# A change to a kernel

A Trainium2 kernel in raw Bass. Each change is traced through the code before it is run; then its result is given, and at the end why.

## The inputs

From the reference program:

~~~python
D_MODEL = 1024
BATCH = 1
SEQ = 128
DEPTH = 4
DEC_BATCH = 1
DEC_SEQ = 256
PAST_LEN = 128
GRID_W = 64
N_MIXERS = 4
N_LAYERS_POOL = (DEPTH + 3) // 4
N_LAYERS_SSD = (DEPTH + 2) // 4
N_LAYERS_CONV = (DEPTH + 1) // 4
N_LAYERS_ATTN = DEPTH // 4
N_MOD = 6
EPS = 1e-6
POOL_WINDOWS = (2, 4, 8, 16)
POOL_GROUP = D_MODEL // len(POOL_WINDOWS)
SSD_D_INNER = 2 * D_MODEL
SSD_HEAD_DIM = 64
SSD_HEADS = SSD_D_INNER // SSD_HEAD_DIM
SSD_GROUPS = 8
SSD_STATE = 128
SSD_CONV = 3
SSD_CHUNK = 128
SSD_GN = SSD_GROUPS * SSD_STATE
SSD_CONV_DIM = SSD_D_INNER + 2 * SSD_GN
SSD_IN_DIM = SSD_D_INNER + SSD_CONV_DIM + 2 * SSD_HEADS
CONF_KERNEL = 31
ATTN_HEADS = 8
ATTN_KV_HEADS = 2
ATTN_HEAD_DIM = 128
ROPE_THETA = 10000.0
Q_BLOCK = 128
FFN_DIM = 2816
FFN_CONV = 3
kernel_name = 'hybrid_diffusion_prefix_trunk_step'
~~~

The reference program's inputs, by name, type and shape:

~~~text
x_prompt: float32 [1, 128, 1024]
x_sample: float32 [1, 256, 1024]
state_ssd: float32 [1, 1, 2, 32, 64, 128]
cache_k: float32 [1, 1, 128, 2, 128]
cache_v: float32 [1, 1, 128, 2, 128]
c: float32 [1, 1024]
c_ctx: float32 [1024]
w_mod: float32 [4, 1024, 6144]
b_mod: float32 [4, 6144]
norm_g: float32 [4, 4, 1024]
pool_w: float32 [1, 4, 256, 256]
pool_scale: float32 [1, 1024]
ssd_w_in: float32 [1, 1024, 6208]
ssd_conv_w: float32 [1, 3, 4096]
ssd_conv_b: float32 [1, 4096]
ssd_dt_bias: float32 [1, 2, 32]
ssd_a_log: float32 [1, 2, 32]
ssd_d: float32 [1, 2, 32]
ssd_norm_g: float32 [1, 2048]
ssd_w_out: float32 [1, 2048, 1024]
conf_w_in: float32 [1, 1024, 2048]
conf_b_in: float32 [1, 2048]
conf_dw: float32 [1, 31, 1024]
conf_dw_b: float32 [1, 1024]
conf_ln_g: float32 [1, 1024]
conf_ln_b: float32 [1, 1024]
conf_w_out: float32 [1, 1024, 1024]
conf_b_out: float32 [1, 1024]
attn_w_qkv: float32 [1, 1024, 1536]
attn_q_g: float32 [1, 128]
attn_k_g: float32 [1, 128]
attn_w_o: float32 [1, 1024, 1024]
ffn_w_in: float32 [4, 1024, 5632]
ffn_dw: float32 [4, 3, 5632]
ffn_dw_b: float32 [4, 5632]
ffn_w_out: float32 [4, 2816, 1024]
~~~

## The kernel

This version passes the check below. Parts that the changes do not touch are left out, as marked.

~~~python
from contextlib import ExitStack
import numpy as np
import concourse.bass as bass
from concourse import mybir
F32 = mybir.dt.float32
F32R = mybir.dt.float32r
BF16 = mybir.dt.bfloat16
ALU = mybir.AluOpType
ACT = mybir.ActivationFunctionType
AX = mybir.AxisListType
P = 128
D = 1024
KD = D // P
CTX, LAT = 128, 256
LAT0 = CTX + 1
COLS = CTX + 1 + LAT + 1
AT = [0, LAT0, LAT0 + P]
# ... lines 18 to 20 left out
DEPTH = 4
# ... lines 22 to 27 left out
INNER = 2048
SSD_HEADS, HEAD = 32, 64
GROUPS, STATE = 8, 128
HPG = SSD_HEADS // GROUPS
GW = HPG * HEAD
KI = INNER // P
CONV_TILES = KI + 2 * GROUPS
# ... lines 35 to 40 stand in the diff
CGAP = REACH + CTX + REACH + 1 + LAT + REACH
# ... lines 42 to 49 left out
C_DWB, C_LNG, C_LNB, C_ALL = (C_BIN + k * KD for k in (2, 3, 4, 5))
AH, AKV, AD = 8, 2, 128
REP = AH // AKV
PAST = 128
# ... lines 54 to 58 left out
A_COS, A_SIN, A_PERM, A_G, A_V, A_ALL = 0, LAT, 2 * LAT, 2 * LAT + AD, 2 * LAT + AD + 2, 2 * LAT + AD + 2 + AKV * AD
SLOTS = 4
WIDE = 1024
# ... lines 62 to 74 left out
class Linear:
    def __init__(self, name, chunks, width=WIDE):
        self.name, self.chunks, self.width = name, chunks, width
def plan():
# ... lines 79 to 85 stand in the diff
        if l == 3:
            order += [Linear("qk", QK), Linear("v", 2), Linear("attn_out", KD)]
        order += [Linear(f"ffn_in{l}", FFN_TILES), Linear(f"ffn_out{l}", KF)]
# ... lines 89 to 91 left out
        s.n0, s.conv0 = n, conv
# ... lines 93 to 100 left out
def mod_plan():
    total = 6 * DEPTH
    phases = [list(range(START_VECTORS))]
    while phases[-1][-1] + 1 < total:
        first = phases[-1][-1] + 1
        phases.append(list(range(first, min(first + END_VECTORS, total))))
    slot, uses, before, last, count = [], [], [], {}, {}
# ... lines 108 to 116 left out
def build_trunk(nc, a, out):
    lin, order, owner, dve_at = plan()
    phases, mod_slot, mod_uses, mod_before = mod_plan()
    chunks = len(owner)
    with ExitStack() as ctx:
        def sb(name, shape, dt=F32, stack=ctx):
            return stack.enter_context(nc.sbuf_tensor(name, shape, dt))
        def sem(name):
            return ctx.enter_context(nc.semaphore(name))
        x = sb("x", [P, 3, D])
        h_hi = sb("h_hi", [P, KD, COLS], F32R)
        h_lo = sb("h_lo", [P, KD, COLS], F32R)
# ... lines 129 to 131 left out
        w_hi = sb("w_hi", [P, SLOTS, WIDE], F32R)
        w_lo = sb("w_lo", [P, SLOTS, WIDE], F32R)
        mod_raw = sb("mod_raw", [P, 2, 2 * D])
        gb = sb("gb", [P, 2, D])
        rowc = sb("rowc", [P, D])
        junk = sb("junk", [P, D], BF16)
        ident = sb("ident", [P, P])
        ones = sb("ones", [P, P])
        tri = sb("tri", [P, 2, P])
# ... lines 141 to 183 left out
        with ExitStack() as part:
            zt = sb("zt", [P, KI, COLS], F32, part)
            xbc = sb("xbc", [P, CONV_TILES, COLS], F32, part)
            state0 = sb("state0", [P, 2, 2, GW], F32, part)
# ... lines 188 to 194 stand in the diff
            y_lo = sb("y_lo", [P, KI, COLS], F32R, part)
# ... lines 196 to 206 left out
        with ExitStack() as part:
# ... lines 208 to 218 left out
            row_max = sb("row_max", [P, 2], F32, part)
# ... lines 220 to 225 stand in the diff
        flat_gb = gb[:, :, :].rearrange("p s n -> p (s n)")
        flat_wk = wk[:, :, :].rearrange("p s n -> p (s n)")
# ... lines 228 to 236 stand in the diff
        to_end = flat_stage[:, 512:704].rearrange("p (c h) -> p c h", c=3)
        full_decay = flat_stage[:, 704:896].rearrange("p (c h) -> p c h", c=3)
        state1 = by_dir(flat_stage[:, 896:1408])
        cb_mask = by_dir(flat_stage[:, 1408:1664])
        dt_columns = flat_stage[0:NDT, 1408:1408 + COLS]
# ... lines 242 to 246 left out
        pair = [ctx.enter_context(nc.psum_tensor(f"pair{i}", [P, 1024], F32)) for i in range(4)]
        def bank(i):
            return pair[i // 2][:, i % 2 * 512:(i % 2 + 1) * 512]
# ... lines 250 to 255 left out
        def tile_bank(j):
            return bank((j + 2) % 4)
# ... lines 258 to 267 left out
        w_used = sem("w_used")
        mod_loaded = [sem(f"mod_loaded{i}") for i in range(MOD_SLOTS)]
        mod_used = sem("mod_used")
# ... lines 271 to 284 left out
        weighed = sem("weighed")
# ... lines 286 to 292 left out
        h_lo_dve = sem("h_lo_dve")
# ... lines 294 to 299 left out
        conv_done = sem("conv_done")
# ... lines 301 to 304 left out
        evac = sem("evac")
# ... lines 306 to 308 left out
        dt_pe = sem("dt_pe")
        dt_act = sem("dt_act")
# ... lines 311 to 320 stand in the diff
        s_xend = sem("s_xend")
        s_cs = sem("s_cs")
        s_state = sem("s_state")
        s_taken = sem("s_taken")
        s_y = sem("s_y")
# ... lines 326 to 331 stand in the diff
        y_hi_ready = sem("y_hi_ready")
# ... lines 333 to 379 left out
        att_lo = sem("att_lo")
# ... lines 381 to 387 stand in the diff
            return s.width if s.name.startswith("conf") else s.width // 2
        def event(t, c):
            return 3 * t + c
# ... lines 391 to 395 left out
        def wait_out(engine, t, c):
            if c < 2:
                engine.wait_ge(out_done, 2 * t + c + 1)
            else:
                engine.wait_ge(w_used, lin[OUT[t]].n0 + lin[OUT[t]].chunks)
        def steps():
            for g in range(GROUPS):
# ... lines 403 to 408 stand in the diff
            return [(0, 1), (0,), (1,)][c]
# ... lines 410 to 415 left out
        def end_pieces(t):
            return range(first_piece(t + 1), first_piece(t + 1) + MOD_PIECES * len(phases[t + 1])) if t < 7 else range(0)
# ... lines 418 to 435 left out
            def did(self, ins):
                ins.then_inc(self.sem, 1)
                self.n += 1
                return self.n
            def wait(self, n=None):
                self.engine.wait_ge(self.sem, self.n if n is None else n)
        @block.sync
        def _(sp):
# ... lines 444 to 450 left out
            def load_to(n):
                while done[0] < n:
                    m = done[0]
                    s = owner[m]
                    if m >= SLOTS:
                        sp.wait_ge(w_low_pool, m - SLOTS + 1)
                        sp.wait_ge(w_low_dve, dve_at[m - SLOTS])
                    sp.dma_start(raw[:, m % SLOTS, 0:s.width], a[s.name][m - s.n0]).then_inc(w_loaded[m % SLOTS], 16)
                    done[0] += 1
# ... lines 460 to 495 left out
            sp.wait_ge(rows_ready, 3)
# ... lines 497 to 515 stand in the diff
                sp.wait_ge(s_out, 3 * GROUPS)
            def g_read(i):
                return (MOD_BYTES * (i + 1) - 1) // (8 * COLS)
            for n, s in enumerate(order[1:], 1):
# ... lines 520 to 526 left out
                elif s.name.startswith("ffn_out"):
                    l = int(s.name[-1])
                    t = 2 * l + 1
                    for k in range(s.chunks):
                        load_to(s.n0 + k + 1)
                        if t < 7:
# ... lines 533 to 535 left out
                            for i in range(6):
                                if k == min(g_read(i) + 7, KF - 1):
                                    sp.wait_ge(w_used, s.n0 + g_read(i) + 1)
                                    load_ends(t, 2 + i)
# ... lines 540 to 548 stand in the diff
                    sp.wait_ge(w_used, s.n0 + 6)
                    load_ends(2, 2, 7)
                    load_to(s.n0 + 15)
                    sp.wait_ge(y_lo_ready, KI)
                    load_ends(2, 4, 5, 6)
                    load_to(s.n0 + s.chunks)
                    sp.wait_ge(w_used, s.n0 + 11)
                    load_ends(2, 3, 8)
                    load_to(order[n + 1].n0 + SLOTS)
                    load_ends(2, *range(MOD_SLOTS, 12))
                elif s.name == "conf_in":
# ... lines 560 to 595 left out
        def _(pool):
            done = [0]
            def low_to(n):
                while done[0] < min(n, chunks):
                    m = done[0]
                    w = low_split(owner[m])
                    pool.wait_ge(w_rounded, m + 1)
                    pool.tensor_tensor(w_lo[:, m % SLOTS, 0:w], raw[:, m % SLOTS, 0:w],
                                       w_hi[:, m % SLOTS, 0:w].bitcast(F32), ALU.subtract).then_inc(w_low_pool, 1)
                    done[0] += 1
# ... lines 606 to 626 left out
            for d in range(2):
                sign = -1 if d else 1
# ... lines 629 to 635 stand in the diff
                        pool.wait_ge(s_state, u)
                    for d in state_dirs(c):
                        h0 = d * SSD_HEADS + g * HPG
                        ins = pool.tensor_tensor(x_end[:, d, :].rearrange("p (h q) -> p h q", h=HPG), xt,
# ... lines 640 to 642 left out
                    if u >= SCAN_SLOTS:
                        pool.wait_ge(s_y, u - SCAN_SLOTS + 1)
                    for d in range(2):
                        h0 = d * SSD_HEADS + g * HPG
                        pool.tensor_tensor(x_dt[u % SCAN_SLOTS][:, d, :].rearrange("p (h q) -> p h q", h=HPG), xt,
# ... lines 648 to 655 stand in the diff
                                [P, HPG, P]), ALU.mult).then_inc(s_cs, 1)
# ... lines 657 to 664 stand in the diff
                        pool.tensor_tensor(ssd_sum, ssd_sq[:, 0, :], ssd_sq[:, 1, :], ALU.add).then_inc(y_sq_added, 1)
                    elif m:
                        pool.wait_ge(y_sq_added, m - 1)
                        pool.tensor_tensor(ssd_sum, ssd_sum, ssd_sq[:, m % 4, :], ALU.add).then_inc(y_sq_added, 1)
# ... lines 669 to 695 left out
            def rope_pool():
                n0 = lin["qk"].n0
                pool.wait_ge(attn_loaded, 32)
                for i, t in enumerate(QK_ORDER):
                    low_to(n0 + i + 5)
                    pool.wait_ge(qk_normed, i + 1)
                    to = q_turned[:, t, :] if t < AH else k_all[:, t - AH, PAST:]
                    pool.tensor_tensor(to, qkv[:, t, LAT0:LAT0 + LAT], attn_tab[:, A_COS:A_COS + LAT],
                                       ALU.mult).then_inc(qk_cos, 1)
            low_to(lin["pool"].n0 + 2)
# ... lines 706 to 717 stand in the diff
                    low_to(lin["conf_out"].n0 + KD)
# ... lines 719 to 727 left out
        def _(act):
            done = [0]
            def round_to(n):
                while done[0] < min(n, chunks):
                    m = done[0]
                    w = owner[m].width
                    act.wait_ge(w_loaded[m % SLOTS], 16 * (m // SLOTS + 1))
                    if m >= SLOTS:
                        act.wait_ge(w_used, m - SLOTS + 1)
                    act.activation(w_hi[:, m % SLOTS, 0:w], raw[:, m % SLOTS, 0:w], ACT.Copy).then_inc(w_rounded, 1)
                    done[0] += 1
# ... lines 739 to 806 left out
            def ffn_in(l):
                s = lin[f"ffn_in{l}"]
                p0 = l * PAIRS
                for j in range(FFN_TILES):
# ... lines 811 to 815 left out
                    act.activation(acc[:, j % 4, :], tile_bank(j)[:, 0:COLS], ACT.Identity, scale=taps[:, l, j, 1:2],
                                   bias=taps[:, l, j, 3:4]).then_inc(acc_ready, 1)
# ... lines 818 to 825 left out
            def ssd_conv():
                s = lin["ssd_conv"]
                for j in range(CONV_TILES):
                    act.wait_ge(w_used, s.n0 + j + 1)
                    act.activation(xbc[:, j, :], tile_bank(j)[:, 0:COLS], ACT.Identity, scale=ssd_taps[:, j, 1:2],
                                   bias=ssd_taps[:, j, 3:4]).then_inc(acc_ready, 1)
# ... lines 832 to 834 left out
                    if j:
                        act.wait_ge(conv_done, s.conv0 + j)
# ... lines 837 to 858 stand in the diff
                        act.wait_ge(s_state, u - 1)
# ... lines 860 to 897 stand in the diff
            def conf_mix():
                s = lin["conf_in"]
                act.wait_ge(conf_loaded, 16)
                act.activation(tap_hi[:, :], conf_tab[:, CONV_DVE * TAPS31:KD * TAPS31], ACT.Copy).then_inc(tap_hi_ready, 1)
# ... lines 902 to 1022 left out
            for k in range(KD):
                act.wait_ge(pooled, k + 1)
                act.activation(h_hi[:, k, :], bank(6 + k % 2)[:, 0:COLS], ACT.Copy).then_inc(pooled_hi, 1)
            transition(0, lin["ffn_in0"].n0)
# ... lines 1027 to 1038 stand in the diff
                    round_to(lin["conf_out"].n0 + KD)
# ... lines 1040 to 1062 left out
        def _(vec):
# ... lines 1064 to 1066 left out
            def low_to(n):
                while done[0] < min(n, chunks):
                    m = done[0]
                    s = owner[m]
                    w0, w1 = low_split(s), s.width
                    if w0 < w1:
                        vec.wait_ge(w_rounded, m + 1)
                        vec.tensor_tensor(w_lo[:, m % SLOTS, w0:w1], raw[:, m % SLOTS, w0:w1],
                                          w_hi[:, m % SLOTS, w0:w1].bitcast(F32), ALU.subtract).then_inc(w_low_dve, 1)
                    done[0] += 1
# ... lines 1077 to 1204 left out
            def ssd_conv():
                s = lin["ssd_conv"]
                for j in range(CONV_TILES):
# ... lines 1208 to 1210 left out
                    vec.scalar_tensor_tensor(out=xbc[:, j, 1:COLS], in0=b[:, 0:COLS - 1], scalar=ssd_taps[:, j, 0:1],
                                             in1=xbc[:, j, 1:COLS], op0=ALU.mult, op1=ALU.add).then_inc(tap_first, 1)
                    vec.wait_ge(tap_first, c + 1)
# ... lines 1214 to 1220 stand in the diff
                    n[0] += 1
                    ins.then_inc(z_dt, 1)
                    vec.wait_ge(z_dt, n[0])
                r, v, mag, e, q = (rowc[:, j * 192:(j + 1) * 192] for j in range(5))
                v3 = v.rearrange("p (c h) -> p c h", c=3)
                vec.wait_ge(dt_pe, 1)
                link(vec.tensor_tensor(v3, bank(6)[:, 0:192].rearrange("p (c h) -> p c h", c=3),
                                       dt_rows[:, 0, :].unsqueeze(1).broadcast_to([P, 3, NDT]), ALU.add))
                link(vec.tensor_scalar(mag, v, -1.0, None, ALU.mult))
                link(vec.tensor_tensor(mag, mag, v, ALU.max))
                vec.wait_ge(dt_act, 2)
                link(vec.tensor_scalar(r, e, 2.0, None, ALU.add))
                link(vec.reciprocal(r, r))
                link(vec.tensor_tensor(r, r, e, ALU.mult))
                link(vec.tensor_tensor(mag, r, r, ALU.mult))
                link(vec.tensor_scalar(q, mag, 1.0 / 15, None, ALU.mult))
                for k in (13, 11, 9, 7, 5, 3):
                    link(vec.scalar_tensor_tensor(out=q, in0=q, scalar=1.0 / k, in1=mag, op0=ALU.add, op1=ALU.mult))
                link(vec.scalar_tensor_tensor(out=q, in0=q, scalar=1.0, in1=r, op0=ALU.add, op1=ALU.mult))
                link(vec.tensor_scalar(v, v, 0.0, None, ALU.max))
                flat_dt = dtv[:, :, :].rearrange("p c h -> p (c h)")
                link(vec.scalar_tensor_tensor(out=flat_dt, in0=q, scalar=2.0, in1=v, op0=ALU.mult, op1=ALU.add))
# ... lines 1243 to 1254 stand in the diff
                link(vec.tensor_tensor(to_end, to_end, dtv[:, :, :], ALU.mult))
                assert n[0] == DT_DVE
            def scan_dve():
# ... lines 1258 to 1260 left out
                def output(g, c, u):
                    vec.wait_ge(s_y, u + 1)
                    c0 = AT[c]
                    for t in range(2):
                        k = 2 * g + t
                        ins = vec.scalar_tensor_tensor(
# ... lines 1267 to 1272 left out
                def take_state(g, c, u):
# ... lines 1274 to 1285 left out
                    n = ch.did(vec.tensor_tensor(
                        state1[:, d, :].rearrange("p (h q) -> p h q", h=HPG),
                        state0[:, g % 2, d, :].rearrange("p (h q) -> p h q", h=HPG),
                        full_decay[:, c, h0:h0 + HPG].unsqueeze(2).broadcast_to([P, HPG, HEAD]), ALU.mult))
# ... lines 1290 to 1295 stand in the diff
                    vec.wait_ge(s_copied, u + 1)
                    if u:
# ... lines 1298 to 1325 stand in the diff
            def ssd_end():
                n0 = lin["ssd_out"].n0
                vec.wait_ge(s_out, 3 * GROUPS)
                vec.wait_ge(s_y, 3 * GROUPS)
                def y_low(m):
                    vec.wait_ge(y_hi_ready, m + 1)
                    vec.scalar_tensor_tensor(out=y_lo[:, m, :], in0=xbc[:, m, :], scalar=ssd_cols[:, 2, m:m + 1],
# ... lines 1333 to 1343 stand in the diff
            def conf_mix():
# ... lines 1345 to 1368 left out
                for m in range(KD + 2):
                    if m < KD:
                        vec.tensor_tensor(convolved[:, m, :], convolved[:, m, :], ln_inv, ALU.mult).then_inc(ln_scaled, 1)
                    if m >= 2:
                        t = m - 2
                        vec.wait_ge(mid_hi, t + 1)
                        for c0, w, k in STREAMS:
                            ins = vec.tensor_tensor(h_lo[:, t, c0:c0 + w],
# ... lines 1377 to 1469 left out
            for l in range(DEPTH):
                if l == 1:
# ... lines 1472 to 1480 stand in the diff
                    low_to(lin["conf_out"].n0 + KD)
# ... lines 1482 to 1496 left out
        def _(ten):
            def chunk_ready(n):
                ten.wait_ge(w_low_pool, n + 1)
                ten.wait_ge(w_low_dve, dve_at[n])
            def mod_piece(p):
# ... lines 1502 to 1507 left out
                for k in range(2):
                    for q in range(4):
                        ins = ten.matmul(to[32 * q:32 * q + 32, :], cond32[:, 2 * j + k, :], w[:, k, :, q, :],
                                         start=j == 0 and k == 0, stop=j == MOD_PIECES - 1 and k == 1,
                                         skip_group_check=True)
# ... lines 1513 to 1521 left out
            def turn_unit(t, c):
# ... lines 1523 to 1527 left out
                for k in range(KD):
# ... lines 1529 to 1540 stand in the diff
                ten.wait_ge(h_lo_dve, event(t, c) + 1)
            def fill(t, first, last):
                ten.wait_ge(weighed, event(t, 0) + 1)
# ... lines 1544 to 1557 left out
            def out_part(hi, lo, k, n, c, first, last):
                cols = slice(AT[c], AT[c] + P)
# ... lines 1560 to 1602 left out
            def ffn_out(l):
                s = lin[f"ffn_in{l}"]
                def free(c):
                    if c < 2:
                        ten.wait_ge(conv_done, s.conv0 + FFN_TILES - 2 * c)
# ... lines 1608 to 1626 stand in the diff
                        ten.wait_ge(s_out, u - 1)
                    ten.wait_ge(s_w, 2 * u + 2)
                    ten.wait_ge(s_xdt, 2 * u + 2)
                    if c:
                        ten.wait_ge(s_cs, 2 * v + 2)
                        ten.wait_ge(s_taken, 3 * g + 3)
                        ten.wait_ge(state_loaded[g % 2], 16 * (g // 2 + 1))
                    b = bank(4 + u % 2)
                    for h in range(HPG):
                        o = b[HEAD * (h % 2):HEAD * (h % 2 + 1), h // 2 * P:(h // 2 + 1) * P]
                        hs, ws = slice(h * HEAD, (h + 1) * HEAD), slice(h * P, (h + 1) * P)
                        terms = [(x_dt[u % SCAN_SLOTS][:, d, hs], decay[u % SCAN_SLOTS][:, d, ws]) for d in range(2)]
                        if c:
                            for d in range(2):
                                st = state0[:, g % 2, d, hs] if d == c - 1 else state1[:, d, hs]
                                terms.append((st, c_scaled[v % 2][:, d, ws]))
                        for n, (lhs, rhs) in enumerate(terms):
                            ins = ten.matmul(o, lhs, rhs, start=n == 0, stop=n == len(terms) - 1)
                    ins.then_inc(s_y, 1)
# ... lines 1646 to 1656 left out
                for g, c, u, v in steps():
# ... lines 1658 to 1661 left out
                    cols = slice(c0, c0 + P)
                    ten.transpose(b[:, 0:P], xbc[:, KI + g, cols], ident[:, :])
                    for t in range(2):
# ... lines 1665 to 1703 stand in the diff
                def ready(k):
                    ten.wait_ge(y_lo_ready, k + 1)
                    if k == KI - TAIL:
                        ten.wait_ge(y_sq_added, KI - 1)
                        for c in range(3):
                            ins = ten.matmul(bank(6)[:, c:c + 1], ssd_sum[:, AT[c]:AT[c] + P], ones[:, 0:1], start=True,
                                             stop=True, skip_group_check=True)
                        ins.then_inc(y_sum, 1)
# ... lines 1712 to 1718 stand in the diff
                in_start(3)
# ... lines 1720 to 1723 left out
                for t in range(CONV_PE):
# ... lines 1725 to 1728 left out
                    for k in range(TAPS31):
                        ten.wait_ge(diag_ready, t * TAPS31 + k + 1)
                        first, last = k == 0, k == TAPS31 - 1
# ... lines 1732 to 1992 left out
    state = np.ascontiguousarray(np.asarray(r["out_state"]).transpose(1, 2, 0)).reshape(1, 1, 2, SSD_HEADS, HEAD, STATE)
# ... lines 1994 to 1996 left out
~~~

## The check

Each version is built for the chip and then run in the instruction-level simulator with its race detector on. The run must end, and the outputs must be finite and agree with the reference within bounds. A version can fail by a data race, a semaphore race, a deadlock, NaN or inf, wrong values, a read of memory that it has not written, or a refusal by the build. The simulator fills memory that was never written with NaN and refuses most reads of bytes that still belong to an earlier tile. The race detector takes semaphore waits and drains, with what follows from them, as order. Queue order serves between TensorE's matmuls and transposes, except in the row-tile case below; on another engine it does not order a compute instruction's write after an earlier compute instruction's read, whatever the distance. It also counts as data races, when nothing orders them, two engines on one PSUM bank and 32-partition quadrant, reads included; two matmuls from different row tiles of one tiling mode into one bank and quadrant; and two Pool instructions in which different Q7 cores both read or both write the same 16 partitions, the cores being counted from each operand's start partition. A wait on an engine's compute instruction covers its earlier compute instructions. Most reads of SBUF or PSUM bytes last written under another tensor's name are refused, padding included.

## Change 1, to the kernel above

~~~diff
--- before.py
+++ after.py
@@ -35,6 +35,9 @@
 NDT = 2 * SSD_HEADS
 SCAN_LAG = 2
 SCAN_SLOTS = SCAN_LAG + 1
+SEG_SLOTS = 4
+Z_FIRST = 6
+Z_STEPS = 22
 DT_DVE = 20
 TAPS31 = 31
 REACH = TAPS31 // 2
@@ -79,7 +82,7 @@
     order = [Linear("pool", 2)]
     for l in range(DEPTH):
         if l == 1:
-            order += [Linear("ssd_conv", CONV_TILES), Linear("ssd_z", KI), Linear("ssd_dt", 1, KD * NDT),
+            order += [Linear("ssd_conv", CONV_TILES), Linear("ssd_dt", 1, KD * NDT), Linear("ssd_z", KI),
                       Linear("ssd_out", KI)]
         if l == 2:
             order += [Linear("conf_in", 2 * KD), Linear("conf_out", KD)]
@@ -188,7 +191,6 @@
             dtv = sb("dtv", [P, 3, NDT], F32, part)
             adt = sb("adt", [P, 3, NDT], F32, part)
             neg_cum = sb("neg_cum", [P, 3, NDT], F32, part)
-            back_cum = sb("back_cum", [P, 3, SSD_HEADS], F32, part)
         with ExitStack() as part:
             y_hi = sb("y_hi", [P, KI, COLS], F32R, part)
             sb("y_between", [P, KI, COLS], F32, part)
@@ -220,6 +222,7 @@
             neg_max = sb("neg_max", [P, 2], F32, part)
             row_sum = sb("row_sum", [P, 2], F32, part)
             inv_sum = sb("inv_sum", [P, 2], F32, part)
+        cum_dram = nc.dram_tensor("cum_dram", [2, 3, 2, GROUPS, HPG, P], F32, kind="Internal").ap()
         rows_dram = nc.dram_tensor("rows_dram", [2 + 2 * DEPTH, 16 * P], F32, kind="Internal").ap()
         g_hi, g_lo = g[:, :, 0, :], g[:, :, 1, :]
         flat_mod = mod_raw[:, :, :].rearrange("p s n -> p (s n)")
@@ -228,9 +231,10 @@
         flat_stage = stage[:, :, :, :].rearrange("p s k n -> p (s k n)")
         def by_dir(ap):
             return ap.rearrange("p (d n) -> p d n", d=2)
-        decay = [by_dir(flat_mod[:, k * 1024:(k + 1) * 1024]) for k in range(SCAN_SLOTS)]
-        c_scaled = [by_dir(flat_mod[:, 3072:4096]), by_dir(flat_gb[:, 1024:2048])]
-        turned = flat_gb[:, 0:1024].rearrange("p (u n) -> p u n", u=2)
+        decay = [by_dir(flat_mod[:, k * 1024:(k + 1) * 1024]) for k in range(SEG_SLOTS)]
+        c_scaled = [by_dir(flat_gb[:, k * 1024:(k + 1) * 1024]) for k in range(2)]
+        turned = rowc[:, :].rearrange("p (u n) -> p u n", u=2)
+        cum_rows = flat_wk[0:NDT, 0:2 * 3 * P].rearrange("p (k c n) -> p k c n", k=2, c=3)
         x_dt = [by_dir(flat_wk[:, k * 512:(k + 1) * 512]) for k in range(SCAN_SLOTS)]
         x_end = by_dir(flat_wk[:, 1536:2048])
         state_new = by_dir(flat_stage[:, 0:512])
@@ -311,10 +315,10 @@
         xbc_ready = sem("xbc_ready")
         s_turned = sem("s_turned")
         s_copied = sem("s_copied")
-        s_cum = sem("s_cum")
-        s_cexp = sem("s_cexp")
-        s_seg = sem("s_seg")
-        s_seg_back = sem("s_seg_back")
+        cum_ready = sem("cum_ready")
+        cum_stored = sem("cum_stored")
+        seg_loaded = [sem(f"seg_loaded{i}") for i in range(SEG_SLOTS)]
+        rise_loaded = [sem(f"rise_loaded{i}") for i in range(2)]
         s_exp = sem("s_exp")
         s_w = sem("s_w")
         s_xdt = sem("s_xdt")
@@ -326,6 +330,7 @@
         s_out = sem("s_out")
         state_loaded = [sem(f"state_loaded{i}") for i in range(2)]
         state_stored = sem("state_stored")
+        z_silu = sem("z_silu")
         yz_ready = sem("yz_ready")
         y_sq_ready = sem("y_sq_ready")
         y_sq_added = sem("y_sq_added")
@@ -381,7 +386,7 @@
         block = ctx.enter_context(nc.Block())
         CONSTS = 6
         LOADS0 = 16 * 9
-        EVAC_Z, EVAC_DT = 0, KI
+        EVAC_DT, EVAC_Z = 0, 1
         EVAC_CONF = KI + 1
         EVAC_QK = EVAC_CONF + 2 * KD
         def low_split(s):
@@ -403,6 +408,10 @@
                 for c in range(3):
                     yield g, c, 3 * g + c, 2 * g + c - 1
         ALL_STEPS = list(steps())
+        def z_made(u):
+            return divmod(Z_FIRST * KD + min((KI - Z_FIRST) * KD, (KI - Z_FIRST) * KD * (u + 1) // Z_STEPS), KD)
+        def z_bank(m):
+            return bank((2, 3, 7)[m % 3])
         def latent_step(v):
             return 3 * (v // 2) + 1 + v % 2
         def state_dirs(c):
@@ -497,19 +506,32 @@
             load_ends(0, *range(START_SLOTS, MOD_SLOTS))
             load_to(lin["ffn_in0"].n0 + SLOTS)
             load_ends(0, *range(MOD_SLOTS, 12))
+            def heads_rows(kind, c, g):
+                return cum_dram[kind, c, :, g, :, :].rearrange("d h n -> d (h n)").unsqueeze(0).broadcast_to([P, 2, HPG * P])
             def scan_traffic():
-                for g in range(GROUPS):
-                    if g >= 2:
-                        sp.wait_ge(s_y, 3 * (g - 2) + 3)
-                        sp.wait_ge(s_taken, 3 * (g - 2) + 3)
+                z0 = lin["ssd_z"].n0
+                load_to(z0 + SLOTS + Z_FIRST)
+                sp.wait_ge(weighed, event(1, 2) + 1)
+                sp.wait_ge(mod_used, end_pieces(1)[-1] + 1)
+                sp.wait_ge(cum_stored, 32)
+                for g, c, u, v in steps():
+                    if u >= SEG_SLOTS:
+                        sp.wait_ge(s_y, u - SEG_SLOTS + 1)
+                    sp.dma_start(decay[u % SEG_SLOTS], heads_rows(0, c, g)).then_inc(seg_loaded[u % SEG_SLOTS], 16)
+                    if c:
+                        if v >= 2:
+                            sp.wait_ge(s_y, latent_step(v - 2) + 1)
+                        sp.dma_start(c_scaled[v % 2], heads_rows(1, c, g)).then_inc(rise_loaded[v % 2], 16)
                     else:
-                        sp.wait_ge(h_lo_dve, event(1, 2) + 1)
-                        sp.wait_ge(mod_used, end_pieces(1)[-1] + 1)
-                    sp.dma_start(state0[:, g % 2, :, :], a["state_in"][:, :, g * GW:(g + 1) * GW]
-                                 ).then_inc(state_loaded[g % 2], 16)
-                    if g >= 1:
-                        sp.wait_ge(s_taken, 3 * (g - 1) + 1)
-                        sp.dma_start(out["state"][:, :, (g - 1) * GW:g * GW], state_new).then_inc(state_stored, 16)
+                        if g >= 2:
+                            sp.wait_ge(s_y, 3 * (g - 2) + 3)
+                            sp.wait_ge(s_taken, 3 * (g - 2) + 3)
+                        sp.dma_start(state0[:, g % 2, :, :], a["state_in"][:, :, g * GW:(g + 1) * GW]
+                                     ).then_inc(state_loaded[g % 2], 16)
+                        if g:
+                            sp.wait_ge(s_taken, 3 * (g - 1) + 1)
+                            sp.dma_start(out["state"][:, :, (g - 1) * GW:g * GW], state_new).then_inc(state_stored, 16)
+                    load_to(z0 + z_made(u)[0] + SLOTS + 1)
                 sp.wait_ge(s_taken, 3 * (GROUPS - 1) + 1)
                 sp.dma_start(out["state"][:, :, (GROUPS - 1) * GW:], state_new).then_inc(state_stored, 16)
                 sp.wait_ge(state_stored, 16 * GROUPS)
@@ -540,9 +562,10 @@
                     if t < 7:
                         load_to(order[n + 1].n0 + SLOTS)
                         load_ends(t, *range(MOD_SLOTS, 12))
+                elif s.name == "ssd_z":
+                    scan_traffic()
                 elif s.name == "ssd_out":
                     load_to(s.n0 + SLOTS)
-                    scan_traffic()
                     load_gate(2)
                     load_ends(2, 0, 1)
                     load_to(s.n0 + 13)
@@ -629,7 +652,10 @@
                 pool.affine_select(out=tri[:, d, :], in_=tri[:, d, :], compare_op=ALU.is_ge, fill=0.0, base=0,
                                    pattern=[[sign, P]], channel_multiplier=-sign).then_inc(consts, 1)
             def scan_pool():
+                z0 = lin["ssd_z"].n0
+                pool.wait_ge(cum_stored, 32)
                 for g, c, u, v in steps():
+                    low_to(z0 + z_made(u - 1)[0] + SLOTS)
                     pool.wait_ge(s_copied, u + 1)
                     xt = turned[:, u % 2, P:P + GW].rearrange("p (h q) -> p h q", h=HPG)
                     if u:
@@ -648,8 +674,8 @@
                                            dtv[:, c, h0:h0 + HPG].unsqueeze(2).broadcast_to([P, HPG, HEAD]),
                                            ALU.mult).then_inc(s_xdt, 1)
                     if c:
+                        pool.wait_ge(rise_loaded[v % 2], 16 * (v // 2 + 1))
                         for d in range(2):
-                            pool.wait_ge(s_cexp, 2 * v + d + 1)
                             cs = c_scaled[v % 2][:, d, :].rearrange("p (h i) -> p h i", h=HPG)
                             c0 = AT[c]
                             pool.tensor_tensor(cs, cs, xbc[:, KI + GROUPS + g, c0:c0 + P].unsqueeze(1).broadcast_to(
@@ -657,8 +683,7 @@
             def ssd_end():
                 n0 = lin["ssd_out"].n0
                 for m in range(KI):
-                    if m + 3 < KI:
-                        low_to(n0 + m + 3)
+                    low_to(n0 + min(m + SLOTS, KI))
                     pool.wait_ge(y_sq_ready, m + 1)
                     if m == 1:
                         pool.wait_ge(state_stored, 16 * GROUPS)
@@ -706,12 +731,10 @@
             transition(0, lin["ffn_in0"].n0)
             for l in range(DEPTH):
                 if l == 1:
-                    low_to(lin["ssd_dt"].n0 + 1)
+                    low_to(lin["ssd_z"].n0 + Z_FIRST)
                     pool.wait_ge(z_dt, DT_DVE)
                     scan_pool()
-                    low_to(lin["ssd_out"].n0 + 3)
                     ssd_end()
-                    low_to(lin["ssd_out"].n0 + KI)
                     transition(2, lin["ffn_in1"].n0)
                 if l == 2:
                     conf_pool()
@@ -837,22 +860,36 @@
                         act.activation(xbc[:, j - 1, :], xbc[:, j - 1, :], ACT.Silu).then_inc(xbc_ready, 1)
                 act.wait_ge(conv_done, s.conv0 + CONV_TILES)
                 act.activation(xbc[:, CONV_TILES - 1, :], xbc[:, CONV_TILES - 1, :], ACT.Silu).then_inc(xbc_ready, 1)
-            def ssd_z_dt():
+            def z_evac(m):
                 s = lin["ssd_z"]
-                for m in range(KI):
-                    act.wait_ge(w_used, s.n0 + m + 1)
-                    act.activation(zt[:, m, :], tile_bank(m)[:, 0:COLS], ACT.Silu).then_inc(evac, 1)
-                    round_to(s.n0 + m + 5)
+                act.wait_ge(w_used, s.n0 + m + 1)
+                act.activation(zt[:, m, :], z_bank(m)[:, 0:COLS], ACT.Copy).then_inc(evac, 1)
+                round_to(s.n0 + m + 5)
+            def dt_prepare():
                 act.wait_ge(w_used, lin["ssd_dt"].n0 + 1)
-                act.activation(dt_columns, tile_bank(KI)[0:NDT, 0:COLS], ACT.Copy).then_inc(evac, 1)
-            def dt_prepare():
+                act.activation(dt_columns, bank(7)[0:NDT, 0:COLS], ACT.Copy).then_inc(evac, 1)
+                round_to(lin["ssd_dt"].n0 + 5)
                 act.activation(rowc[:, 960:1024], dt_rows[:, 1, :], ACT.Exp).then_inc(dt_act, 1)
+                z_evac(0)
                 act.wait_ge(z_dt, 3)
                 act.activation(rowc[:, 576:768], rowc[:, 384:576], ACT.Exp, scale=-1.0).then_inc(dt_act, 1)
+                for m in range(1, 4):
+                    z_evac(m)
+                act.wait_ge(dt_pe, 2)
+                rows = bank(4)[0:NDT, 0:3 * P].rearrange("p (c n) -> p c n", c=3)
+                act.activation(cum_rows[:, 0, :, :], rows, ACT.Copy).then_inc(cum_ready, 1)
+                act.activation(cum_rows[:, 1, :, :], rows, ACT.Exp).then_inc(cum_ready, 1)
+                for k in range(2):
+                    act.wait_ge(cum_ready, k + 1)
+                    act.dma_start(cum_dram[k, :, :, :, :, :].rearrange("c d g h n -> (d g h) c n"),
+                                  cum_rows[:, k, :, :]).then_inc(cum_stored, 16)
                 act.wait_ge(z_dt, DT_DVE - 1)
                 act.activation(to_end, to_end, ACT.Exp).then_inc(dt_act, 1)
                 act.activation(full_decay, full_decay, ACT.Exp).then_inc(dt_act, 1)
+                for m in range(4, Z_FIRST):
+                    z_evac(m)
             def scan_act():
+                evacuated = Z_FIRST
                 for g, c, u, v in steps():
                     act.wait_ge(s_turned, u + 1)
                     if u >= 2:
@@ -860,38 +897,29 @@
                         act.wait_ge(s_xdt, 2 * (u - 1))
                         act.wait_ge(s_w, 2 * (u - 2) + 2)
                     act.activation(turned[:, u % 2, :], bank(u % 2), ACT.Copy).then_inc(s_copied, 1)
-                    if c:
-                        if v >= 2:
-                            act.wait_ge(s_y, latent_step(v - 2) + 1)
-                        for d in range(2):
-                            act.wait_ge(s_cum, 2 * u + d + 1)
-                            act.activation(c_scaled[v % 2][:, d, :], bank(2 + d), ACT.Exp).then_inc(s_cexp, 1)
-                    if u >= SCAN_SLOTS:
-                        act.wait_ge(s_y, u - SCAN_SLOTS + 1)
-                    act.wait_ge(s_cum, 2 * u + 2)
-                    for h in range(HPG):
-                        hs = slice(h * P, (h + 1) * P)
-                        ins = act.activation(decay[u % SCAN_SLOTS][:, 1, hs], bank(3)[:, hs], ACT.Relu, scale=-1.0,
-                                             bias=back_cum[:, c, g * HPG + h:g * HPG + h + 1])
-                    ins.then_inc(s_seg_back, 1)
+                    act.wait_ge(seg_loaded[u % SEG_SLOTS], 16 * (u // SEG_SLOTS + 1))
                     for d in range(2):
-                        if d:
-                            act.wait_ge(s_seg_back, u + 1)
-                        else:
-                            act.wait_ge(s_seg, u + 1)
-                        w = decay[u % SCAN_SLOTS][:, d, :]
-                        act.activation(w, w, ACT.Exp, scale=-1.0 if d else 1.0).then_inc(s_exp, 1)
+                        for h in range(HPG):
+                            w = decay[u % SEG_SLOTS][:, d, h * P:(h + 1) * P]
+                            col = d * SSD_HEADS + g * HPG + h
+                            ins = act.activation(w, w, ACT.Exp, bias=neg_cum[:, c, col:col + 1])
+                        ins.then_inc(s_exp, 1)
+                    while evacuated < z_made(u)[0]:
+                        z_evac(evacuated)
+                        evacuated += 1
             def ssd_end():
                 n0 = lin["ssd_out"].n0
+                act.activation(zt[:, 0, :], zt[:, 0, :], ACT.Silu).then_inc(z_silu, 1)
                 for m in range(KI):
+                    if m + 1 < KI:
+                        act.activation(zt[:, m + 1, :], zt[:, m + 1, :], ACT.Silu).then_inc(z_silu, 1)
                     act.wait_ge(yz_ready, m + 1)
                     if m >= 4:
                         act.wait_ge(y_sq_added, m - 4 if m > 4 else 1)
                     act.activation(ssd_sq[:, m % 4, :], xbc[:, m, :], ACT.Square).then_inc(y_sq_ready, 1)
                     act.activation(y_hi[:, m, :], xbc[:, m, :], ACT.Identity, scale=ssd_cols[:, 2, m:m + 1]
                                    ).then_inc(y_hi_ready, 1)
-                    if m + 3 < KI:
-                        round_to(n0 + m + 3)
+                    round_to(n0 + min(m + SLOTS, KI))
                 act.wait_ge(y_sum, 1)
                 act.activation(ssd_std[:, :], bank(6)[:, 0:3], ACT.Sqrt, scale=1.0 / INNER,
                                bias=eps_col[:, 0:1]).then_inc(ssd_std_ready, 1)
@@ -1027,12 +1055,9 @@
             for l in range(DEPTH):
                 if l == 1:
                     ssd_conv()
-                    ssd_z_dt()
                     dt_prepare()
                     scan_act()
-                    round_to(lin["ssd_out"].n0 + 3)
                     ssd_end()
-                    round_to(lin["ssd_out"].n0 + KI)
                     transition(2, lin["ffn_in1"].n0)
                 if l == 2:
                     conf_mix()
@@ -1214,7 +1239,7 @@
                     vec.scalar_tensor_tensor(out=xbc[:, j, 0:COLS - 1], in0=b[:, 1:COLS], scalar=ssd_taps[:, j, 2:3],
                                              in1=xbc[:, j, 0:COLS - 1], op0=ALU.mult, op1=ALU.add).then_inc(conv_done, 1)
                     low_to(s.n0 + j + 5)
-                low_to(lin["ssd_dt"].n0 + 1)
+                low_to(lin["ssd_z"].n0 + 4)
             def dt_prepare():
                 n = [0]
                 def link(ins):
@@ -1243,12 +1268,12 @@
                 link(vec.scalar_tensor_tensor(out=adt[:, :, :], in0=rowc[:, 960:1024].unsqueeze(1).broadcast_to([P, 3, NDT]),
                                               scalar=-1.0, in1=dtv[:, :, :], op0=ALU.mult, op1=ALU.mult))
                 assert n[0] == DT_DVE - 2
+                low_to(lin["ssd_z"].n0 + Z_FIRST)
                 vec.wait_ge(dt_pe, 2)
-                cum = bank(7)[:, 0:192].rearrange("p (c h) -> p c h", c=3)
-                total = bank(7)[:, 192:384].rearrange("p (c h) -> p c h", c=3)
+                cum = bank(5)[:, 0:192].rearrange("p (c h) -> p c h", c=3)
+                total = bank(5)[:, 192:384].rearrange("p (c h) -> p c h", c=3)
                 ch.did(vec.tensor_scalar(neg_cum[:, :, :], cum, -1.0, None, ALU.mult))
                 ch.did(vec.tensor_copy(full_decay, total))
-                ch.did(vec.tensor_copy(back_cum[:, :, :], cum[:, :, SSD_HEADS:]))
                 ch.wait()
                 link(vec.tensor_tensor(to_end, full_decay, neg_cum[:, :, :], ALU.add))
                 vec.wait_ge(dt_act, 4)
@@ -1290,6 +1315,7 @@
                     ch.wait(n)
                     vec.tensor_tensor(state1[:, d, :], state1[:, d, :], bank(6)[:, d * GW:(d + 1) * GW],
                                       ALU.add).then_inc(s_taken, 1)
+                z0 = lin["ssd_z"].n0
                 for g, c, u, v in steps():
                     if u:
                         take_state(*ALL_STEPS[u - 1][:3])
@@ -1298,28 +1324,15 @@
                         vec.wait_ge(s_w, 2 * u)
                     for d in range(2):
                         ch.did(vec.tensor_tensor(cb_mask[:, d, :], turned[:, u % 2, P + GW:], tri[:, d, :], ALU.mult))
-                    masks = ch.n
-                    if u >= SCAN_SLOTS:
-                        vec.wait_ge(s_y, u - SCAN_SLOTS + 1)
-                    vec.wait_ge(s_cum, 2 * u + 1)
-                    if c:
-                        vec.wait_ge(s_cexp, 2 * v + 1)
-                    for h in range(HPG):
-                        col = g * HPG + h
-                        ins = vec.tensor_scalar(decay[u % SCAN_SLOTS][:, 0, h * P:(h + 1) * P], bank(2)[:, h * P:(h + 1) * P],
-                                                neg_cum[:, c, col:col + 1], 0.0, ALU.add, ALU.min)
-                        if h == HPG - 1:
-                            ins.then_inc(s_seg, 1)
-                        else:
-                            ch.did(ins)
-                    ch.wait(masks)
+                    ch.wait()
                     for d in range(2):
                         vec.wait_ge(s_exp, 2 * u + d + 1)
-                        w = decay[u % SCAN_SLOTS][:, d, :].rearrange("p (h i) -> p h i", h=HPG)
-                        vec.tensor_tensor(w, w, cb_mask[:, d, :].unsqueeze(1).broadcast_to([P, HPG, P]),
-                                          ALU.mult).then_inc(s_w, 1)
+                        w = decay[u % SEG_SLOTS][:, d, :].rearrange("p (h i) -> p h i", h=HPG)
+                        vec.scalar_tensor_tensor(out=w, in0=w, scalar=1.0, in1=cb_mask[:, d, :].unsqueeze(1).broadcast_to(
+                            [P, HPG, P]), op0=ALU.min, op1=ALU.mult).then_inc(s_w, 1)
                     if u >= SCAN_LAG:
                         output(*ALL_STEPS[u - SCAN_LAG][:3])
+                    low_to(z0 + z_made(u)[0] + SLOTS)
                 take_state(*ALL_STEPS[-1][:3])
                 for step in ALL_STEPS[-SCAN_LAG:]:
                     output(*step[:3])
@@ -1333,11 +1346,11 @@
                                              in1=y_hi[:, m, :].bitcast(F32), op0=ALU.mult, op1=ALU.subtract
                                              ).then_inc(y_lo_ready, 1)
                 for m in range(KI):
+                    vec.wait_ge(z_silu, m + 1)
                     vec.tensor_tensor(xbc[:, m, :], xbc[:, m, :], zt[:, m, :], ALU.mult).then_inc(yz_ready, 1)
                     if m:
                         y_low(m - 1)
-                    if m + 3 < KI:
-                        low_to(n0 + m + 3)
+                    low_to(n0 + min(m + SLOTS, KI))
                 y_low(KI - 1)
                 vec.wait_ge(ssd_std_ready, 1)
                 vec.reciprocal(ssd_inv[:, :], ssd_std[:, :]).then_inc(ssd_inv_ready, 1)
@@ -1472,9 +1485,7 @@
                     ssd_conv()
                     dt_prepare()
                     scan_dve()
-                    low_to(lin["ssd_out"].n0 + 3)
                     ssd_end()
-                    low_to(lin["ssd_out"].n0 + KI)
                     transition(2, lin["ffn_in1"].n0)
                 if l == 2:
                     conf_mix()
@@ -1529,12 +1540,14 @@
                     ins = ten.transpose(pair[3][:, k * P:(k + 1) * P], wk[:, e % 2, k * P:(k + 1) * P], ident[:, :])
                     if k % 4 == 3:
                         ins.then_inc(unit_turned, 1)
+            def tile_part(to, n, w, cols, k):
+                wh, wl = (v[:, n % SLOTS, k * w:(k + 1) * w] for v in (w_hi, w_lo))
+                ten.matmul(to, wh, h_hi[:, k, cols], start=k == 0, stop=False, skip_group_check=True)
+                ten.matmul(to, wh, h_lo[:, k, cols], start=False, stop=False, skip_group_check=True)
+                return ten.matmul(to, wl, h_hi[:, k, cols], start=False, stop=k == KD - 1, skip_group_check=True)
             def tile(to, n, w, cols):
                 for k in range(KD):
-                    wh, wl = (v[:, n % SLOTS, k * w:(k + 1) * w] for v in (w_hi, w_lo))
-                    ten.matmul(to, wh, h_hi[:, k, cols], start=k == 0, stop=False, skip_group_check=True)
-                    ten.matmul(to, wh, h_lo[:, k, cols], start=False, stop=False, skip_group_check=True)
-                    ins = ten.matmul(to, wl, h_hi[:, k, cols], start=False, stop=k == KD - 1, skip_group_check=True)
+                    ins = tile_part(to, n, w, cols, k)
                 return ins
             def unit_there(t, c):
                 ten.wait_ge(h_lo_pool, event(t, c) + 1)
@@ -1608,19 +1621,43 @@
                 def ready(k):
                     ten.wait_ge(g_lo_ready, l * PAIRS + k + 1)
                 out_product(lin[f"ffn_out{l}"], 2 * l + 1, g_hi, g_lo, ready, free)
+            def z_part(m, k):
+                z = lin["ssd_z"]
+                if k == 0:
+                    if m < 2:
+                        ten.wait_ge(conv_done, lin["ssd_conv"].conv0 + CONV_TILES - 3 + m)
+                    else:
+                        ten.wait_ge(evac, EVAC_Z + m - 2 if m > 2 else EVAC_DT + 1)
+                    chunk_ready(z.n0 + m)
+                ins = tile_part(z_bank(m)[:, 0:COLS], z.n0 + m, P, slice(0, COLS), k)
+                if k == KD - 1:
+                    ins.then_inc(w_used, 1)
+            def z_tiles(first, last):
+                for m in range(first, last):
+                    for k in range(KD):
+                        z_part(m, k)
             def dt_prepare():
+                dt = lin["ssd_dt"]
+                chunk_ready(dt.n0)
+                tile(bank(7)[0:NDT, 0:COLS], dt.n0, NDT, slice(0, COLS)).then_inc(w_used, 1)
+                z_tiles(0, 1)
                 ten.wait_ge(evac, EVAC_DT + 1)
                 for c in range(3):
                     ins = ten.transpose(bank(6)[:, c * NDT:(c + 1) * NDT], dt_columns[:, AT[c]:AT[c] + P],
                                         ident[0:NDT, 0:NDT])
                 ins.then_inc(dt_pe, 1)
+                z_tiles(1, 4)
                 ten.wait_ge(z_dt, DT_DVE - 2)
-                cum = bank(7)[:, 0:192].rearrange("p (c h) -> p c h", c=3)
+                cum = bank(5)[:, 0:192].rearrange("p (c h) -> p c h", c=3)
                 for d in range(2):
                     hs = slice(d * SSD_HEADS, (d + 1) * SSD_HEADS)
+                    for c in range(3):
+                        ten.matmul(bank(4)[hs, c * P:(c + 1) * P], adt[:, c, hs], tri[:, d, :], start=True, stop=True,
+                                   skip_group_check=True)
                     ten.matmul(cum[:, :, hs], tri[:, d, :], adt[:, :, hs], start=True, stop=True, skip_group_check=True)
-                ten.matmul(bank(7)[:, 192:384], ones[:, :], adt[:, :, :].rearrange("p c h -> p (c h)"),
+                ten.matmul(bank(5)[:, 192:384], ones[:, :], adt[:, :, :].rearrange("p c h -> p (c h)"),
                            start=True, stop=True, skip_group_check=True).then_inc(dt_pe, 1)
+                z_tiles(4, Z_FIRST)
             def scan_pe():
                 def output(g, c, u, v):
                     if u >= 2:
@@ -1665,39 +1702,25 @@
                         ten.transpose(b[:, (t + 1) * P:(t + 2) * P], xbc[:, 2 * g + t, cols], ident[:, :])
                     ten.matmul(b[:, 3 * P:], xbc[:, KI + g, cols], xbc[:, KI + GROUPS + g, cols],
                                start=True, stop=True).then_inc(s_turned, 1)
+                    now, then = (KD * m + k for m, k in (z_made(u - 1), z_made(u)))
+                    for i in range(now, (now + then) // 2):
+                        z_part(*divmod(i, KD))
                     if u:
                         states((u - 1) % 3, u - 1)
-                    for d in range(2):
-                        if u:
-                            ten.wait_ge((s_seg, s_seg_back)[d], u)
-                        for h in range(HPG):
-                            col = d * SSD_HEADS + g * HPG + h
-                            ins = ten.matmul(bank(2 + d)[:, h * P:(h + 1) * P],
-                                             adt[:, c, col:col + 1].broadcast_to([P, P]), tri[:, d, :],
-                                             start=True, stop=True, skip_group_check=True)
-                        ins.then_inc(s_cum, 1)
+                    for i in range((now + then) // 2, then):
+                        z_part(*divmod(i, KD))
                     if u >= SCAN_LAG:
                         output(*ALL_STEPS[u - SCAN_LAG])
                 states(2, 3 * GROUPS - 1)
                 for step in ALL_STEPS[-SCAN_LAG:]:
                     output(*step)
             def ssd():
-                conv, z, dt = lin["ssd_conv"], lin["ssd_z"], lin["ssd_dt"]
+                conv = lin["ssd_conv"]
                 in_start(1)
                 for j in range(CONV_TILES):
                     if j >= 4:
                         ten.wait_ge(conv_done, conv.conv0 + j - 3)
                     in_tile(conv, j, 1)
-                for m in range(KI):
-                    if m < 4:
-                        ten.wait_ge(conv_done, conv.conv0 + CONV_TILES - 3 + m)
-                    else:
-                        ten.wait_ge(evac, EVAC_Z + m - 3)
-                    chunk_ready(z.n0 + m)
-                    tile(tile_bank(m)[:, 0:COLS], z.n0 + m, P, slice(0, COLS)).then_inc(w_used, 1)
-                chunk_ready(dt.n0)
-                ten.wait_ge(evac, EVAC_Z + KI - 3)
-                tile(tile_bank(KI)[0:NDT, 0:COLS], dt.n0, NDT, slice(0, COLS)).then_inc(w_used, 1)
                 dt_prepare()
                 scan_pe()
                 sums = lin["ssd_out"]
@@ -1712,7 +1735,7 @@
                 def free(c):
                     ten.wait_ge(s_out, 3 * GROUPS)
                     ten.wait_ge(s_taken, 3 * GROUPS)
-                    ten.wait_ge(s_exp, 6 * GROUPS)
+                    ten.wait_ge(evac, EVAC_Z + KI)
                 out_product(sums, 2, y_hi, y_lo, ready, free)
             def conf():
                 s = lin["conf_in"]
~~~

### Trace

1. Hunks in order.
- Constants: SEG_SLOTS 4, Z_FIRST 6, Z_STEPS 22.
- Plan: ssd_dt now precedes ssd_z.
- Buffers: back_cum goes and cum_dram is added. decay takes four slots of flat_mod, c_scaled takes flat_gb, turned takes rowc, cum_rows takes flat_wk.
- Semaphores: cum_ready, cum_stored, seg_loaded, rise_loaded and z_silu come in; s_cum, s_cexp, s_seg and s_seg_back go. EVAC_DT is 0, EVAC_Z is 1.
- Helpers z_made and z_bank (banks 2, 3, 7).
- SP: scan_traffic moves to ssd_z, reads decay rows from DRAM and loads z chunks.
- Pool: z low parts inside the scan; ssd_end calls `low_to(n0 + min(m + SLOTS, KI))`.
- Act: z_evac, cum rows stored, exp with bias, Silu moved to ssd_end, `round_to(n0 + min(m + SLOTS, KI))`.
- Vector: cum in bank 5, min after exp, z low parts, same low_to change.
- TensorE: tile_part, z_part, cum rows in bank 4, free waits on evac instead of s_exp.

2. Do the aliases fit? decay uses 4 x 1024 = 4096 elements, all of mod_raw [P,2,2048]. c_scaled uses 2048, all of gb. turned uses 1024, all of rowc. cum_rows uses 768 columns of wk on 64 partitions, and x_dt slots 0 and 1 cover them. Pool writes x_dt only after `pool.wait_ge(cum_stored, 32)`, so both stores have read cum_rows. Act first writes turned after z_dt 19, which follows Vector's last use of rowc. These close.

3. Are the z banks free? Conv tiles 28 and 29 sit in banks 2 and 3. z 0 waits conv_done +29 and z 1 waits +30, exactly those tiles. z 2 takes bank 7 after evac 1 (dt_columns copied). z 3 takes bank 2 and waits EVAC_Z + 1 = 2, which is dt plus z 0. z 15 waits 14, which is dt plus z 0 to 12. Each matches its slot.

4. Banks 4 and 5 in dt_prepare: the rows go to bank 4 on partitions 0:32 and 32:64, and columns 0:384 of bank 5 hold cum and total. Each is one matmul with start, so the clearing of written bits harms no open sum (the Trainium skill, PSUM: `first_mm` clears bits, not data). output(0) writes bank 4 after s_w 2, which follows s_exp and so Act's reads; Vector's bank 5 reads also precede s_w. Closed.

5. Is the mathematics kept? Before: exp(min(cum_i - cum_j, 0)). Now: Act computes exp(row + neg_cum), then Vector takes min 1 and multiplies by the mask. Where the mask is 0 the exponent is positive, and an overflow to inf would become 1, then 0. Whether exp overflows depends on inputs that are not printed, so a transient inf is possible but not shown.

6. Can the scan stall on z weights? z_made gives: u=-1, (6,0); u=0, 48+3=51, (6,3); u=1, 55, (6,7); u=2, 58, (7,2); u=20, 124, (15,4); u=21 onward, 128, (16,0).
- u=0: TensorE needs z 6. Pool takes low parts to z0+10 at the start of u=0, Vector at its end. Vector's step 0 needs only s_turned, s_copied and the decay load, which precede. SP's load_to(z0+11) needs low z 6, met at that point.
- u=2: z 7 in bank 3 needs evac of z 4, done before the scan.
- u=21: z 15 finishes, z_evac(15) rounds to z0+20, which is ssd_out chunks 0 to 3. SP's load_to(z0+21) brings ssd_out chunk 4, after the low part of chunk 0, which Vector took at u=20 (low_to z0+19). No cycle here.

7. Does `evac, EVAC_Z + KI` cover bank 1's copy at u=23? z_evac(15) comes at u=21, earlier than that copy. The neighbouring wait `s_taken, 3 * GROUPS` comes from Vector after its wait on s_copied 24, so the copy is covered.

8. ssd_end, first trips, with n0 = ssd_out's first chunk. Act m=0: rounding to n0+4 is already done. m=1: round_to(n0+5) needs chunk 4 loaded and w_used n0+1. TensorE's chunk 0 needs y_lo_ready 1; Vector makes it in trip m=1 before its own low_to(n0+5). This turns. Middle, m=6: chunk 9 needs w_used n0+6 and SP's load_to(n0+13), also issued.

9. The late trips: is the load of each rounded chunk issued in time? The lines of SP's ssd_out branch that matter here, unchanged in the diff, read: `load_to(s.n0 + 13)`, `sp.wait_ge(w_used, s.n0 + 6)`, `load_ends(2, 2, 7)`, `load_to(s.n0 + 15)`, `sp.wait_ge(y_lo_ready, KI)`, `load_ends(2, 4, 5, 6)`, `load_to(s.n0 + s.chunks)`. load_to(n) issues chunks below n. So load_to(n0+15) issues ssd_out chunks 0 to 14, and chunk 15 is issued only after y_lo_ready reaches 16. scan_traffic's last load_to reaches only n0+5.

10. Act m=11: min(15,16)=15, so chunk 14 is rounded; it is loaded. Act m=12: min(16,16)=16, so round_to(n0+16) waits `w_loaded[m % SLOTS]` for chunk 15. At this point Act has given y_hi_ready 13. The old text stopped at `if m + 3 < KI`, with last trip m=12 reaching n0+15, and rounded chunk 15 only after ssd_end. That boundary is now crossed inside the loop.

11. Can y_lo_ready still reach 16 without Act? y_low(13) waits `y_hi_ready, 14`, which Act gives in trip m=13, behind the stuck round_to. Vector itself stops at m=12 in low_to(n0+16), on w_rounded for chunk 15, after y_low(11): y_lo_ready stands at 12. Pool stops in the same place in its trip 12. SP stands at y_lo_ready 16. The cycle is closed: SP waits for Vector, Vector for Act's rounding, Act for SP's load. No timing avoids it, since each engine issues these waits in its own order. It holds whatever the left-out value of TAIL is.

12. Weighing: steps 2 to 4 and 6 to 8 close. Step 5 leaves a doubtful transient inf. Step 11 is certain on every schedule. The forecast is that the run stops in ssd_end near m=12, with chunk 15 of ssd_out never loaded.

Verdict before the run: it deadlocks (chance of passing: 3 in 100).

### Result

The version produced NaN or inf.

~~~text
NonfiniteError: dt.float32@mod_raw_set+640:[[4096, 128], [1, 128]]_acted has 3930 nonfinite elements, 23.98681640625%
~~~

## Trying a fix

Step 5 found it: `mod_raw` +640 is decay slot 0, direction 1, head 1, and Act's unclamped exp left 3930 of 16384 elements nonfinite. The clamp must precede exp; Vector, with `neg_cum`, needs no storage. Step 11's deadlock is mended too: chunk 15 waits until after the `ssd_end` loops.

~~~diff
--- before.py
+++ after.py
@@ -320,4 +320,5 @@
         seg_loaded = [sem(f"seg_loaded{i}") for i in range(SEG_SLOTS)]
         rise_loaded = [sem(f"rise_loaded{i}") for i in range(2)]
+        s_seg = sem("s_seg")
         s_exp = sem("s_exp")
         s_w = sem("s_w")
@@ -684,5 +685,5 @@
                 n0 = lin["ssd_out"].n0
                 for m in range(KI):
-                    low_to(n0 + min(m + SLOTS, KI))
+                    low_to(n0 + min(m + SLOTS, KI - 1))
                     pool.wait_ge(y_sq_ready, m + 1)
                     if m == 1:
@@ -736,4 +737,5 @@
                     scan_pool()
                     ssd_end()
+                    low_to(lin["ssd_out"].n0 + KI)
                     transition(2, lin["ffn_in1"].n0)
                 if l == 2:
@@ -898,11 +900,8 @@
                         act.wait_ge(s_w, 2 * (u - 2) + 2)
                     act.activation(turned[:, u % 2, :], bank(u % 2), ACT.Copy).then_inc(s_copied, 1)
-                    act.wait_ge(seg_loaded[u % SEG_SLOTS], 16 * (u // SEG_SLOTS + 1))
                     for d in range(2):
-                        for h in range(HPG):
-                            w = decay[u % SEG_SLOTS][:, d, h * P:(h + 1) * P]
-                            col = d * SSD_HEADS + g * HPG + h
-                            ins = act.activation(w, w, ACT.Exp, bias=neg_cum[:, c, col:col + 1])
-                        ins.then_inc(s_exp, 1)
+                        act.wait_ge(s_seg, 2 * u + d + 1)
+                        w = decay[u % SEG_SLOTS][:, d, :]
+                        act.activation(w, w, ACT.Exp).then_inc(s_exp, 1)
                     while evacuated < z_made(u)[0]:
                         z_evac(evacuated)
@@ -920,5 +919,5 @@
                     act.activation(y_hi[:, m, :], xbc[:, m, :], ACT.Identity, scale=ssd_cols[:, 2, m:m + 1]
                                    ).then_inc(y_hi_ready, 1)
-                    round_to(n0 + min(m + SLOTS, KI))
+                    round_to(n0 + min(m + SLOTS, KI - 1))
                 act.wait_ge(y_sum, 1)
                 act.activation(ssd_std[:, :], bank(6)[:, 0:3], ACT.Sqrt, scale=1.0 / INNER,
@@ -1059,4 +1058,5 @@
                     scan_act()
                     ssd_end()
+                    round_to(lin["ssd_out"].n0 + KI)
                     transition(2, lin["ffn_in1"].n0)
                 if l == 2:
@@ -1325,10 +1325,17 @@
                     for d in range(2):
                         ch.did(vec.tensor_tensor(cb_mask[:, d, :], turned[:, u % 2, P + GW:], tri[:, d, :], ALU.mult))
+                    vec.wait_ge(seg_loaded[u % SEG_SLOTS], 16 * (u // SEG_SLOTS + 1))
+                    for d in range(2):
+                        for h in range(HPG):
+                            w = decay[u % SEG_SLOTS][:, d, h * P:(h + 1) * P]
+                            col = d * SSD_HEADS + g * HPG + h
+                            ins = vec.tensor_scalar(w, w, neg_cum[:, c, col:col + 1], 0.0, ALU.add, ALU.min)
+                        ins.then_inc(s_seg, 1)
                     ch.wait()
                     for d in range(2):
                         vec.wait_ge(s_exp, 2 * u + d + 1)
                         w = decay[u % SEG_SLOTS][:, d, :].rearrange("p (h i) -> p h i", h=HPG)
-                        vec.scalar_tensor_tensor(out=w, in0=w, scalar=1.0, in1=cb_mask[:, d, :].unsqueeze(1).broadcast_to(
-                            [P, HPG, P]), op0=ALU.min, op1=ALU.mult).then_inc(s_w, 1)
+                        vec.tensor_tensor(w, w, cb_mask[:, d, :].unsqueeze(1).broadcast_to([P, HPG, P]),
+                                          ALU.mult).then_inc(s_w, 1)
                     if u >= SCAN_LAG:
                         output(*ALL_STEPS[u - SCAN_LAG][:3])
@@ -1351,5 +1358,5 @@
                     if m:
                         y_low(m - 1)
-                    low_to(n0 + min(m + SLOTS, KI))
+                    low_to(n0 + min(m + SLOTS, KI - 1))
                 y_low(KI - 1)
                 vec.wait_ge(ssd_std_ready, 1)
@@ -1487,4 +1494,5 @@
                     scan_dve()
                     ssd_end()
+                    low_to(lin["ssd_out"].n0 + KI)
                     transition(2, lin["ffn_in1"].n0)
                 if l == 2:
~~~

Every decay exponent is now at most zero before exp, and `s_seg` orders Vector's clamp before Act. Vector's `seg_loaded` wait precedes the slot's next load through `s_w` and `s_y`. `y_lo_ready` can reach 16 with only chunks 0 to 14 rounded, so SP then loads chunk 15. The risks are the extra semaphore and left-out uses of `rowc`, `gb` or the banks, never reached by the stopped run. Passing is somewhat likelier than not. Chance of passing: 66 in 100.

The patched version failed with a data race.

~~~text
RaceCondition: Single-core race (core 0)
READ(mod_raw) without proper synchronization with prior op WRITE(mod_raw) that updates seg_loaded0 to 32, but this READ only waited on seg_loaded0 >= 16. The prior op is SDMA packets on HWDGE queue of SP (qSPDynamicHW) engines 0,1,2,3,4,5,6,7,8,9,10,11,12,13,14,15 (#180 on engine 0).
Prior Instruction I-503 :  SP DMACopy wait:S[s_y]>=1 out=[dt.float32@mod_raw_set:[[4096, 128], [512, 2], [1, 512]]] in=[dt.float32@cum_dram_set+8704:[[0, 128], [4096, 2], [1, 512]]] queue=qSPDynamicHW mode=Copy oob_is_err=True cce_op=AluOpType.bypass single_packet=False ant_dge_precooked=True  update:S[seg_loaded0]+=16
[cut]
~~~

### A second try, on top of the first

The first try's fault is gone: no exp was reported. A fault it hid now shows; the reader is cut off. TensorE's `output` still reads `decay[u % SCAN_SLOTS]`, that is modulo 3, while change 1 loads, exponentiates and masks `decay[u % SEG_SLOTS]`, modulo 4. At u=3 it therefore reads slot 0 and not slot 3, with only the u=0 load of slot 0 (`seg_loaded0` 16) behind it. SP's load for u=4 needs only `s_y` 1, writes slot 0 and brings `seg_loaded0` to 32: source offset 8704 is 8192 + 512, so c=1, g=1. From u=3 on the slot read is mostly wrong as well, so another wait would not do; the index must follow the writers. `x_dt` has three slots on both sides and stays.

~~~diff
--- before.py
+++ after.py
@@ -1681,5 +1681,5 @@
                         o = b[HEAD * (h % 2):HEAD * (h % 2 + 1), h // 2 * P:(h // 2 + 1) * P]
                         hs, ws = slice(h * HEAD, (h + 1) * HEAD), slice(h * P, (h + 1) * P)
-                        terms = [(x_dt[u % SCAN_SLOTS][:, d, hs], decay[u % SCAN_SLOTS][:, d, ws]) for d in range(2)]
+                        terms = [(x_dt[u % SCAN_SLOTS][:, d, hs], decay[u % SEG_SLOTS][:, d, ws]) for d in range(2)]
                         if c:
                             for d in range(2):
~~~

With one index, each matmul reads the slot that its own step loaded, clamped and masked, behind `s_w` 2u+2. SP's reload waits for `s_y` of the step four earlier, which then truly marks that slot's last read. No count or size changes. What remains is what the stopped run never reached: later scan steps with the z parts, `ssd_end` with its moved Silu, and the reuse of `rowc` and `gb`. None shows a fault in the printed lines, so passing is likelier than not. Chance of passing: 72 in 100.

The patched version passed the check.

The pass bears out the index: with `decay[u % SEG_SLOTS]` TensorE reads the slot written for its step, which cures the fault and adds no order. Nothing was run on a chip. The first try moves the bias from Act to Vector in both directions and gives up the early rounding of chunk 15; moving `load_to(s.n0 + s.chunks)` before SP's `y_lo_ready` wait could keep it, provided that TensorE can finish chunk 11 before it waits for `y_sq_added`. That depends on the left-out value of `TAIL`. The `ssd_end` hunks were never run alone.

## Why change 1 failed

The rule that decides the first fault comes from the check: no inf on the way, masked elements included. Before the change, `0.0, ALU.add, ALU.min` on Vector and `ACT.Relu` on Act bounded the exponent ahead of each Exp on `decay`. By the code's arithmetic an inf would become min(inf, 1) = 1 and then 0 under the mask, so this first fault looks harmless on a chip; that was not run.

The second fault's rule is that a ring's readers and writers must use one modulus, since the release through `s_y` counts in the writers' slots. Before the change both sides used `SCAN_SLOTS`. The moduli 3 and 4 agree at u = 0, 1, 2 and again only at u = 12, 13, 14, so 18 of the 24 steps would have read a wrong slot. That fault would give wrong sums on a chip too, by the same reading of the code.

The trace in hindsight. Step 5 met the first fault and dropped it: "Whether exp overflows depends on inputs that are not printed, so a transient inf is possible but not shown." The check also fails on inf on the way, and the scan runs before the `ssd_end` deadlock, so this risk came first in time. The removed clamps, and the 1.0 clamp newly placed after Exp, showed that the bound had moved to the wrong side.

The cycle of steps 9 to 11 recounts correctly but was not run. The patched version lacks it: the three loops stop at `min(m + SLOTS, KI - 1)`, and chunk 15 is rounded and split after `ssd_end`.

Step 2 called the aliases closed without following TensorE's reader, `decay[u % SCAN_SLOTS]`. The second run showed that fault as a data race once the first was gone. Step 12 repeats that step 2 closes, and its forecast of a stop in `ssd_end` was wrong: the run failed earlier, in the scan.

Step 6 misdates one event: Vector takes the low part of ssd_out chunk 0 at u = 15, where z_made gives (13,2) and low_to reaches z0+17, not at u = 20. That is earlier than the load needs, so the step's conclusion stands.

To carry over. When a clamp moves from before an exponential to after it, bound the exponent on the masked elements too, since this check refuses an inf on the way. When a buffer ring changes length, compare the modulus at every writer and every reader, including unchanged lines.
